# A change to a kernel

A Trainium2 kernel in Tile. Each change is traced through the code before it is run; then its result is given, and at the end why.

## The inputs

From the reference program:

~~~python
D_MODEL = 1024
BATCH = 1
SEQ = 256
DEPTH = 1
GLA_HEADS = 4
GLA_DK = 128
GLA_DV = 128
GLA_RANK = 16
GLA_TAU = 16.0
GLA_CHUNK = 16
DIL_PATTERNS = ((128, 1), (512, 4), (2048, 16))
DIL_GROUPS = 3
DIL_HEADS = 4
DIL_DH = 128
DIL_BLOCK = 128
N_GROUPS = 4
EXPERTS_PER_GROUP = 8
N_EXPERTS = N_GROUPS * EXPERTS_PER_GROUP
TOP_K = 2
D_EXPERT = 512
MOE_BLOCK = 128
EPS = 1e-6
GLA_QK_W = GLA_HEADS * GLA_DK
GLA_V_W = GLA_HEADS * GLA_DV
DIL_W = DIL_HEADS * DIL_DH
SPLIT_SIZES = (GLA_QK_W, GLA_QK_W, GLA_V_W, GLA_V_W, GLA_RANK) + (DIL_W,) * (3 * DIL_GROUPS)
IN_COLS = sum(SPLIT_SIZES)
SPLIT_POINTS = tuple(int(v) for v in np.cumsum(SPLIT_SIZES)[:-1])
ALIBI_SLOPES = tuple(2.0 ** (-8.0 * (i + 1) / (DIL_GROUPS * DIL_HEADS)) for i in range(DIL_GROUPS * DIL_HEADS))
DEPTH_2 = 2
N_MEM = 256
NORM_EPS = 1e-6
A_HEAD_DIM = 64
A_WIDTH = D_MODEL // 2
A_HEADS = A_WIDTH // A_HEAD_DIM
A_DECAY_LORA = 64
A_ICLR_LORA = 64
A_GATE_LORA = 128
A_GN_EPS = 64e-5
X_HEADS = 4
def setup_inputs(seed=0):
    out = dict(first_inputs(seed))
    for name, value in second_inputs(seed + 1).items():
        if name != "x":
            out[name + "_2"] = value
    return out
def setup_inputs(seed=0):
    import zlib
    import numpy as np
    out = dict(_drawn_inputs(seed))
    spreads = {}
    factors = {'dil_q_norm_g': 7.616,
     'dil_k_norm_g': 8.0,
     'b_branch_gate': 8.0,
     'b_router_group': 8.0,
     'b_router_expert': 2.797,
     'mem_norm_w_2': 8.0,
     'final_norm_w_2': 8.308,
     'norm_cross_w_2': 8.0,
     'rwkv_w2_2': 7.256,
     'rwkv_k_k_2': 3.857,
     'rwkv_k_a_2': 2.73,
     'rwkv_ln_w_2': 7.967,
     'rwkv_ln_b_2': 7.074,
     'ret_ln_w_2': 7.362,
     'diff_lq1_2': 8.0,
     'diff_lk1_2': 4.355,
     'diff_lq2_2': 64.0,
     'diff_lk2_2': 7.924,
     'diff_ln_w_2': 6.826,
     'norm_mlp_w_2': 3.11}
    for name, (base, spread) in spreads.items():
        noise = np.random.default_rng([zlib.crc32(name.encode()), seed]).standard_normal(out[name].shape)
        drawn = base * np.exp(spread * noise) if base else spread * noise
        out[name] = jnp.asarray(drawn.astype(out[name].dtype))
    for name, factor in factors.items():
        out[name] = (out[name] * factor).astype(out[name].dtype)
    return out
~~~

## The kernel

This version passes the check below. Parts that the changes do not touch are left out, as marked.

~~~python
import math
from contextlib import ExitStack, contextmanager
import numpy as np
import concourse.bass as bass
import concourse.tile as tile
from concourse import mybir
import concourse._compat as _compat
def _warn_once_fixed(msg, *args, **kwargs):
    kwargs.pop("level", None)
_compat.warn_once_per_call_stack = _warn_once_fixed
_compat.log.warn_once_per_call_stack = _warn_once_fixed
try:
# ... lines 13 to 20 left out
OP = mybir.AluOpType
AX = mybir.AxisListType
PSUM = bass.MemoryType.PSUM
EPS = 1e-6
# ... lines 25 to 37 left out
        same = s // blk == q // blk
# ... lines 39 to 92 left out
class K:
    def __init__(s, nc, tc, I, ctx, ring=3):
        s.nc, s.tc, s.I = nc, tc, I
# ... lines 96 to 98 left out
        s.cst = ctx.enter_context(tc.tile_pool(name="cst", bufs=1))
        s.ringp = ctx.enter_context(tc.tile_pool(name="ring", bufs=ring))
        s.cvp = ctx.enter_context(tc.tile_pool(name="cv", bufs=4))
        s.smp = ctx.enter_context(tc.tile_pool(name="sm", bufs=2))
        s.mmp = ctx.enter_context(tc.tile_pool(name="mm", bufs=4, space=PSUM))
        s.psp = ctx.enter_context(tc.tile_pool(name="ps", bufs=4, space=PSUM))
    @contextmanager
    def phase(s, name, t4):
        with s.tc.tile_pool(name=name, bufs=1, reuse_waits="tile") as s.ph:
# ... lines 108 to 110 left out
            with s.tc.tile_pool(name=name + "t", bufs=t4, reuse_waits="tile") as s.t4p:
                yield
    def t4(s, shape, dt=F32, name="t4"):
        return s.t4p.tile([128] + list(shape), dt, name=name, tag="t4", padded_shape=None)
    def small(s, n, name="sml", dt=F32, p=128, bufs=None):
        return s.smp.tile([p, n], dt, name=name, tag="s_" + name, bufs=bufs)
    def one(s, n, name, dt=F32):
        return s.ph.tile([128, n], dt, name=name, tag="o_" + name)
    def mm(s, shape, name="mm"):
        return s.mmp.tile([128] + list(shape), F32, name=name, tag="mm")
    def ps(s, shape, name="ps"):
        return s.psp.tile([128] + list(shape), F32, name=name, tag="ps")
# ... lines 123 to 127 left out
    def pieces(s, w, cols=None):
        kc = w.shape[1]
        lo, hi = cols or (0, w.shape[2])
        c = min(hi - lo, 512)
        step = 512 // c
        return [(k0, min(step, kc - k0), n0, c) for k0 in range(0, kc, step) for n0 in range(lo, hi, c)]
    def split_piece(s, w, k0, nk, n0, c):
        hi = s.cvp.tile([128, nk, c], F32R, name="whi", tag="whi")
        lo = s.cvp.tile([128, nk, c], F32R, name="wlo", tag="wlo")
# ... lines 137 to 148 left out
    def split(s, src, name, scale=1.0):
        hi = s.t4(list(src.shape[1:]), F32R, name + "h")
        lo = s.t4(list(src.shape[1:]), F32R, name + "l")
        s.nc.scalar.mul(hi, src, scale)
        if scale == 1.0:
            s.nc.vector.tensor_sub(lo, src, hi.bitcast(F32))
        else:
            s.nc.vector.scalar_tensor_tensor(lo.rearrange("p a b -> p (a b)"), src.rearrange("p a b -> p (a b)"), scale,
                                             hi.bitcast(F32).rearrange("p a b -> p (a b)"),
                                             op0=OP.mult, op1=OP.subtract)
        return hi, lo
# ... lines 160 to 164 left out
    def tok_steps(s, aT, w, out, ks=None, start=True, stop=True):
        kc = w.shape[1]
        ks = range(kc) if ks is None else ks
        for k0, nk, _, hi, lo in s.split_chunks(w, ks=ks):
            for m in range(2):
                for k in range(k0, k0 + nk):
                    xh, xl = aT[k]
                    ms = slice(m * 128, m * 128 + 128)
# ... lines 173 to 177 left out
        for k0, nk, _, hi, lo in s.split_chunks(w):
# ... lines 179 to 220 left out
    def rsqrt(s, ss, n, div, eps=EPS):
        v = s.small(n, "rv", bufs=4)
        s.nc.vector.tensor_scalar(v, ss, 1.0 / div, eps, op0=OP.mult, op1=OP.add)
        r = s.small(n, "rs", bufs=4)
        s.nc.gpsimd.tensor_tensor(r, v, s.mhalf[:, :n], op=OP.pow)
        return r
    def stat(s):
        return s.small(4, "ss")
    def square(s, ss, x, half):
        nc = s.nc
        hs = slice(half * 512, half * 512 + 512)
# ... lines 232 to 243 left out
    def feat_half(s, x, h, gcol, name, tiles=None):
        nc = s.nc
        hi, lo = tiles or [s.cst.tile([128, 4, 256], F32R, name=f"{name}{a}", tag=f"aT{h}{a}") for a in "hl"]
        for kk in range(0, 4, 2):
            p = s.ps([2, 256], "tp")
# ... lines 249 to 261 left out
    def norm_T(s, x, gcol, name):
        rs = s.norm_scale(x)
# ... lines 264 to 286 left out
    def scaled(s, p, n, row, scale=None):
# ... lines 288 to 300 left out
        s.ident, s.par, s.par2 = pk[:, 0:128], pk[:, 128:128 + NP1], pk[:, 128 + NP1:]
# ... lines 302 to 323 left out
    def gla(s, aT, win):
# ... lines 325 to 371 left out
        for m in range(2):
            p6[m] = s.ps([4, 128], "p6")
            for h in range(4):
                hs = slice(h * 128, h * 128 + 128)
# ... lines 376 to 378 left out
            for h in range(4):
                hs = slice(h * 128, h * 128 + 128)
# ... lines 381 to 416 left out
        on = s.t4([2, 4, 128], name="on")
        for m in range(2):
            p = s.mm([4, 128], "po")
            for h in range(4):
                hs = slice(h * 128, h * 128 + 128)
# ... lines 422 to 427 left out
            p = s.ps([2, 256], "tp")
# ... lines 429 to 433 left out
        hi, lo = s.split(oT, "goT")
        return [(hi[:, h], lo[:, h]) for h in range(4)]
    def head_scale(s, out, p, nh):
# ... lines 437 to 441 left out
        nc.vector.tensor_reduce(sq, j, axis=AX.X, op=OP.add)
        rs = s.rsqrt(sq, nh, e)
# ... lines 444 to 451 left out
            t = s.ps([2, 256], "tp")
# ... lines 453 to 469 left out
    def dilated(s, aT, win, before_softmax):
# ... lines 471 to 507 left out
        nc.vector.tensor_reduce(mx, mxg, axis=AX.X, op=OP.max, negate=True)
# ... lines 509 to 522 left out
        for h in range(4):
            po = s.mm([256], "dpo")
            hs = slice(h * 128, h * 128 + 128)
            for g in range(3):
# ... lines 527 to 534 left out
                nc.tensor.matmul(po[:, 128:], vs[g][:, 1, hs], pT[:, 2], start=False, stop=(g == 2),
                                 skip_group_check=True)
# ... lines 537 to 539 left out
    def part1(s, x, nx):
        nc = s.nc
        I = s.I
# ... lines 543 to 551 left out
        for half in range(2):
# ... lines 553 to 557 left out
            pg = s.proj_feat(gT, wg)
# ... lines 559 to 567 left out
            hi, lo = s.split(gates[0], "mg", 0.5)
# ... lines 569 to 577 left out
        s.before = s.moec[:, 32:160]
# ... lines 579 to 583 left out
        nc.vector.tensor_reduce(mx, v, axis=AX.X, op=OP.max)
# ... lines 585 to 589 left out
        nc.vector.tensor_reduce(ix, c, axis=AX.X, op=OP.min)
# ... lines 591 to 594 left out
    def route(s, x, nx):
# ... lines 596 to 601 left out
        rs, xT = nx["rs"], nx["aT"]
# ... lines 603 to 627 left out
        nc.vector.tensor_reduce(gs, ge, axis=AX.X, op=OP.add)
# ... lines 629 to 667 left out
    def at(s, i, shape, dt=F32, name="at"):
# ... lines 669 to 689 left out
    def expert(s, xe, gu, wd):
        nc = s.nc
        pg = s.ps([2, 128], "pgu")
# ... lines 693 to 704 left out
        py = s.ps([256], "py")
# ... lines 706 to 725 left out
        I = s.I
# ... lines 727 to 744 left out
    def moe(s, x, routed, tab, nx):
# ... lines 746 to 774 left out
        for r in range(4):
            rs = slice(256 * r, 256 * r + 256)
# ... lines 777 to 788 left out
        nc.vector.tensor_reduce(nov, cmp, axis=AX.X, op=OP.add)
# ... lines 790 to 813 left out
    def overflow(s, x, xh, xl, gw, pos, tab):
        nc = s.nc
        I = s.I
        dt, di = tab
        n = nc.values_load(di[0:1, 1:2], min_val=0, max_val=16)
        with s.tc.For_i(0, n, 1) as b:
# ... lines 820 to 848 left out
            for r in range(4):
# ... lines 850 to 853 left out
                rs = slice(256 * r, 256 * r + 256)
                nc.vector.tensor_add(x[:, :, rs], x[:, :, rs], po)
    def load_p2_consts(s):
# ... lines 857 to 865 left out
        s.rwc = b[:, 0:962]
        s.spare = b[:, 1024:2048]
        s.omm = b[:, 962:976]
        nc.vector.tensor_scalar(s.omm, s.par2[:, 56:70], -1.0, 1.0, op0=OP.mult, op1=OP.add)
    def shifted(s, z, f0, dst, nf, Mt):
        nc = s.nc
        nc.vector.memset(Mt[:, :, 0:1], 0.0)
        for f in range(nf):
            c = f0 + f
            nc.scalar.activation(Mt[:, f, 1:257], z[:, f], AF.Copy, scale=s.par2[:, 56 + c:57 + c])
            nc.vector.scalar_tensor_tensor(dst[:, f], z[:, f], s.omm[:, c:c + 1], Mt[:, f, 0:256],
                                           op0=OP.mult, op1=OP.add)
    def rwkv(s, aT, row, win, more):
        nc = s.nc
        par = s.par2
        kt = lambda i, shape, name: s.keep.tile([128] + shape, F32, name=name, tag="mT" + ("0h", "0l", "1h", "1l")[i])
        big = lambda name: s.t4([4, 256], name=name)
        fm = lambda t: t.rearrange("p f t -> p (f t)")
# ... lines 884 to 890 left out
        s.cum64 = s.ph.tile([128, 3, 128], F32R, name="cum64")
        nc.scalar.copy(s.cum64, s.cumf.rearrange("p (a b) -> p a b", a=3))
# ... lines 893 to 910 left out
        for m in range(2):
# ... lines 912 to 915 left out
            nc.scalar.copy(sh[:, m], d)
# ... lines 917 to 919 left out
        for b in range(2):
            p = s.ps([2, 256], "pa")
            for q in range(2):
# ... lines 923 to 925 left out
                nc.scalar.activation(aG[:, f], p[:, q], AF.Sigmoid, bias=par[:, 70 + f:71 + f])
        nc.scalar.activation(sgd, low[:, 1], AF.Sigmoid)
        g = kt(0, [4, 256], "gG")
        for b in range(2):
            p = s.ps([2, 256], "pg")
# ... lines 931 to 933 left out
            nc.scalar.copy(g[:, 2 * b:2 * b + 2], p)
        cdec = -math.exp(-0.5)
        E = [kt(1, [4, 256], "E0")] + [big(f"E{i}") for i in range(1, 4)]
        for m in range(2):
            ms = slice(m * 128, m * 128 + 128)
            for f in range(4):
                fs = slice(f * 128, f * 128 + 128)
# ... lines 941 to 943 left out
                for i in range(3):
                    nc.scalar.activation(E[i][:, f, ms], p[:, i], AF.Exp, scale=cdec)
                nc.scalar.activation(E[3][:, f, ms], p[:, 0], AF.Exp, scale=-cdec)
                if f % 2:
                    s.pump()
        pl = s.ph.tile([128, 4, 4], F32, name="plast")
        nc.vector.tensor_copy(pl, E[0][:, :, 63:256:64])
        s.finish()
        km = big("km")
        for f in range(4):
            nc.vector.tensor_scalar(km[:, f], aG[:, f], 1.0, par[:, 78 + f:79 + f], op0=OP.subtract, op1=OP.mult)
        nc.vector.scalar_tensor_tensor(fm(km), fm(km), 1.0, fm(k), op0=OP.add, op1=OP.mult)
        r = big("rr")
        def put_r():
            for f in range(4):
                nc.vector.tensor_mul(AR[f // 2][:, f % 2, :, 1], r[:, f].rearrange("p (m t) -> p m t", m=2),
                                     E[0][:, f].rearrange("p (m t) -> p m t", m=2))
            for f in range(4):
                nc.vector.scalar_tensor_tensor(r[:, f], r[:, f], par[:, 82 + f:83 + f], km[:, f],
                                               op0=OP.mult, op1=OP.mult)
        AR = [kt(2 + i, [2, 2, 2, 128], "AR") for i in range(2)]
        mixed(0, 0, r, put_r)
        ksq = s.t4([4, 256], name="ksq")
        for f in range(4):
            nc.scalar.activation(ksq[:, f], k[:, f], AF.Square, scale=par[:, 74 + f:75 + f])
        s.pump(2)
        pss = s.ps([2, 8], "pss")
        hi2 = s.rwc[:, 960:962]
# ... lines 972 to 975 left out
        kss = s.small(16, "kss")
        nc.vector.tensor_scalar(kss, pss.rearrange("p m h -> p (m h)"), 1e-24, None, op0=OP.max)
        krs = s.small(16, "krs")
# ... lines 979 to 981 left out
        for m in range(2):
            nc.tensor.transpose(prt[:8, m * 128:m * 128 + 128], krs[:, 8 * m:8 * m + 8], s.ident)
        krT = s.ph.tile([8, 256], F32, name="krT")
# ... lines 985 to 987 left out
        for b in range(2):
# ... lines 989 to 992 left out
            for q in range(2):
                f = 2 * b + q
                nc.vector.scalar_tensor_tensor(kn[:, f], k[:, f], par[:, 74 + f:75 + f], p[:, q],
                                               op0=OP.mult, op1=OP.mult)
        for b in range(2):
            bs = slice(2 * b, 2 * b + 2)
            for q in range(2):
                f = 2 * b + q
                nc.vector.scalar_tensor_tensor(AR[b][:, q, :, 0], E[1][:, f].rearrange("p (m t) -> p m t", m=2), -1.0,
                                               kn[:, f].rearrange("p (m t) -> p m t", m=2), op0=OP.mult, op1=OP.mult)
        nc.vector.tensor_mul(fm(kn), fm(kn), fm(aG))
        Bt = big("Bt")
        nc.vector.tensor_mul(fm(Bt), fm(kn), fm(E[3]))
        Bh = big("Bh")
        nc.gpsimd.tensor_mul(fm(Bh), fm(kn), fm(E[2]))
        s.pump()
        TT = [s.t4([8, 128], name="TT") for _ in range(2)]
        for b in range(2):
            for h in range(2):
                hp = slice(64 * h, 64 * h + 64)
                p = s.ps([2, 2, 128], "ptt")
                for q in range(2):
                    for m in range(2):
                        nc.tensor.matmul(p[:, q, m], Bt[hp, 2 * b + q, m * 128:m * 128 + 128], AR[b][hp, q, m, 0],
                                         start=True, stop=True)
                for q in range(2):
                    u = 4 * q + 2 * h
                    nc.vector.tensor_mul(TT[b][:, u:u + 2], p[:, q],
                                         s.rwc[:, 0:128][:, None, :].to_broadcast([128, 2, 128]))
# ... lines 1022 to 1024 left out
        Kt = big("Kt")
        nc.vector.tensor_mul(fm(Kt), fm(km), fm(E[3]))
        Kh = big("Kh")
        nc.gpsimd.tensor_mul(fm(Kh), fm(km), fm(E[2]))
# ... lines 1029 to 1031 left out
        tok = {}
        def token_major(name, src):
            t = tok[name] = s.t4([2, 512], name="tk" + name)
            for m in range(2):
                p = s.ps([512], "ptk")
                for f in range(4):
                    nc.tensor.transpose(p[:, f * 128:f * 128 + 128], src[:, f, m * 128:m * 128 + 128], s.ident)
                nc.scalar.copy(t[:, m], p)
        s.pump(3)
        token_major("B", Bh)
        token_major("K", Kh)
        inv = s.spare.rearrange("p (a c t) -> p a c t", a=4, c=16)
        TB, XB, pr = inv[:, 0], inv[:, 1:3], inv[:, 3]
# ... lines 1045 to 1048 left out
        for j in range(15):
            col = XB[:, 0, 0:j + 1, j:j + 1].to_broadcast([128, j + 1, 15 - j])
            tb = TB[:, j:j + 1, j + 1:].to_broadcast([128, j + 1, 15 - j])
            rest = XB[:, 0, 0:j + 1, j + 1:]
            nc.gpsimd.tensor_mul(pr[:, 0:j + 1, j + 1:], col, tb)
            nc.gpsimd.tensor_add(rest, rest, pr[:, 0:j + 1, j + 1:])
# ... lines 1055 to 1064 left out
        m16, m32 = s.rwc[:, 512:640], s.rwc[:, 640:768]
        for q in range(2):
            for lev in range(2):
                mk = (m16, m32)[lev][:, None, :].to_broadcast([128, 4, 128])
# ... lines 1069 to 1073 left out
                    z = s.t4([4, 128], name="xz")
                    nc.vector.tensor_mul(z, p, mk)
                    pt = s.ps([4, 128], "pxt")
                    for u in us:
                        nc.tensor.matmul(pt[:, u - u0], z[:, u - u0], XX[0][q][:, u], start=True, stop=True)
                    if lev == 0:
                        px = s.ps([4, 128], "px")
                        for u in us:
                            nc.tensor.matmul(px[:, u - u0], XX[0][q][:, u], z[:, u - u0], start=True, stop=True)
                        nc.vector.tensor_add(XX[1][q][:, u0:u0 + 4], XX[1][q][:, u0:u0 + 4], px)
                    nc.vector.tensor_add(XX[0][q][:, u0:u0 + 4], XX[0][q][:, u0:u0 + 4], pt)
                    s.pump(2)
        s.finish()
        token_major("V", v)
        for b in range(2):
            p = s.ps([2, 256], "pbo")
            nc.tensor.matmul(p, s.rwc[:, 768:896], r[:, 2 * b:2 * b + 2], start=True, stop=True)
            nc.vector.tensor_mul(v[:, 2 * b:2 * b + 2], v[:, 2 * b:2 * b + 2], p)
# ... lines 1092 to 1217 stand in the diff
        for m in range(2):
            nc.vector.tensor_scalar(rope[:, m], s.rope[:, m], rs[:, m:m + 1], None, op0=OP.mult)
        R = {}
        def put_rotated(name, scale):
            def put(p):
                o = s.t4([2, 8, 2, 32], name="ro")
                t = s.t4([2, 8, 2, 32], name="rt")
                for m in range(2):
                    x = p[m].rearrange("p (h a k) -> p h a k", h=8, a=2)
                    cos = rope[:, m, 0:1].to_broadcast([128, 8, 32])
                    sin = rope[:, m, 1:2].to_broadcast([128, 8, 32])
                    nc.vector.tensor_mul(o[:, m, :, 0], x[:, :, 0], cos)
                    nc.vector.tensor_mul(o[:, m, :, 1], x[:, :, 0], sin)
                    nc.vector.tensor_mul(t[:, m, :, 0], x[:, :, 1], sin)
                    nc.vector.tensor_mul(t[:, m, :, 1], x[:, :, 1], cos)
                    nc.vector.tensor_sub(o[:, m, :, 0], o[:, m, :, 0], t[:, m, :, 0])
                    nc.vector.tensor_add(o[:, m, :, 1], o[:, m, :, 1], t[:, m, :, 1])
                out = R[name] = s.t4([4, 256], name="retqk")
                for b in range(2):
                    pt = s.ps([2, 256], "tp")
                    for q in range(2):
                        f = 2 * b + q
                        for m in range(2):
                            nc.tensor.transpose(pt[:, q, m * 128:m * 128 + 128],
                                                o[:, m].rearrange("p h a k -> p (h a k)")[:, f * 128:f * 128 + 128],
                                                s.ident)
                    nc.scalar.mul(out[:, 2 * b:2 * b + 2], pt, scale)
            return put
        def put_v(p):
            v = R["v"] = s.t4([2, 512], name="retv")
            for m in range(2):
                nc.scalar.activation(v[:, m], p[m], AF.Copy, scale=rs[:, m:m + 1])
        def put_g(p):
            sg = R["g"] = s.scaled(p, 4, row)
# ... lines 1252 to 1256 left out
        return R
    def retention(s, R):
        nc = s.nc
        q, k, v, sg = R["q"], R["k"], R["v"], R["g"]
        dmat = [s.t4([4, 256], name="dmat") for _ in range(2)]
        for b in range(2):
            nc.gpsimd.dma_start(dmat[b], s.I["dmat"][:, b * 1024:b * 1024 + 1024].rearrange("p (h i) -> p h i", h=4))
        po = [s.mm([8, 64], "rpo") for _ in range(2)]
        for h in range(8):
            hp = slice(64 * (h % 2), 64 * (h % 2) + 64)
            f = h // 2
            p = s.mm([384], "prs")
            nc.tensor.matmul(p[:, 0:256], k[hp, f, 0:128], q[hp, f], start=True, stop=True)
            nc.tensor.matmul(p[:, 256:384], k[hp, f, 128:256], q[hp, f, 128:256], start=True, stop=True)
            sc = s.cvp.tile([128, 384], F32, name="rsc", tag=("whi", "wlo")[h % 2])
            nc.vector.tensor_mul(sc[:, 0:256], p[:, 0:256], dmat[h // 4][:, h % 4])
            nc.vector.tensor_mul(sc[:, 256:384], p[:, 256:384], dmat[h // 4][:, h % 4, 0:128])
            hs = slice(h * 64, h * 64 + 64)
            nc.tensor.matmul(po[0][:, h], sc[:, 0:128], v[:, 0, hs], start=True, stop=True, skip_group_check=True)
            nc.tensor.matmul(po[1][:, h], sc[:, 128:256], v[:, 0, hs], start=True, stop=False, skip_group_check=True)
            nc.tensor.matmul(po[1][:, h], sc[:, 256:384], v[:, 1, hs], start=False, stop=True, skip_group_check=True)
        on = s.t4([2, 8, 64], name="ron")
        for m in range(2):
            s.head_scale(on[:, m], po[m], 8)
        oT = s.t4([4, 256], name="roT")
        for b in range(2):
            p = s.mm([2, 256], "tp")
            for q in range(2):
                f = 2 * b + q
                for m in range(2):
                    nc.tensor.transpose(p[:, q, m * 128:m * 128 + 128],
                                        on[:, m].rearrange("p h v -> p (h v)")[:, f * 128:f * 128 + 128], s.ident)
            for q in range(2):
                f = 2 * b + q
                nc.vector.scalar_tensor_tensor(oT[:, f], p[:, q], s.par2[:, 94 + f:95 + f], sg[:, f],
                                               op0=OP.mult, op1=OP.mult)
        hi, lo = s.split(oT, "roT")
        return [(hi[:, f], lo[:, f]) for f in range(4)]
    def add_proj(s, x, aT, w, nx, early=()):
        late = [k for k in range(8) if k not in early]
        ws, po = [], []
        for half in range(2):
            ws.append(s.load(w[:, half * 512:half * 512 + 512]))
            po.append([s.mm([512], "pt") for _ in range(2)])
            if early:
                for _ in s.tok_steps(aT, ws[half], po[half], early, True, False):
                    pass
            else:
                s.add_half(x, aT, ws[half], po[half], late, nx, half, early)
        if early:
            yield
            for half in range(2):
                s.add_half(x, aT, ws[half], po[half], late, nx, half, early)
    def add_half(s, x, aT, w, po, ks, nx, half, early):
        hs = slice(half * 512, half * 512 + 512)
        for _ in s.tok_steps(aT, w, po, ks, not early, True):
            pass
        for m in range(2):
            s.nc.vector.tensor_add(x[:, m, hs], x[:, m, hs], po[m])
        s.ready(nx, x, half)
    def hybrid(s, x, cur, nx):
        win = s.I["hyb_w_in_2"][0]
        aT, rs = cur["aT"], cur["rs"]
# ... lines 1320 to 1331 stand in the diff
        xm = [s.t4([1024], name="mem") for _ in range(2)]
        ss = s.small(2, "mss")
        for m in range(2):
            nc.scalar.dma_start(xm[m], s.I["mem_2"][0, m * 128:m * 128 + 128])
            j = s.t4([1024], name="junk")
            nc.scalar.activation(j, xm[m], AF.Square, accum_out=ss[:, m:m + 1])
        rs = s.rsqrt(ss, 2, 1024)
        for m in range(2):
            nc.vector.tensor_scalar(xm[m], xm[m], rs[:, m:m + 1], None, op0=OP.mult)
        s.mT = []
        for h in range(2):
            tiles = [s.keep.tile([128, 4, 256], F32R, name=f"mT{h}{a}") for a in "hl"]
            s.mT += s.feat_half(xm, h, s.par2[:, 0:8], "mem", tiles)
    def mem_kv(s, l, i, w):
        nc = s.nc
        d = s.tc.dram_tile([128] + ([4, 256] if i < 2 else [2, 512]), F32, name="spill")
        s.kv[l].append(d)
        for b in range(2):
            p = s.ps([2, 256], "pkv")
            done = s.pre.pop(id(w), (None, []))[1]
            for j, pc in enumerate(s.pieces(w, (256 * b, 256 * b + 256))):
                k0, nk, _, hi, lo = done[j] if j < len(done) else s.split_piece(w, *pc)
                for k in range(k0, k0 + nk):
                    xh, xl = s.mT[k]
                    for f in range(2):
                        fs = slice(f * 128, f * 128 + 128)
                        if i < 2:
                            s.mm3(p[:, f], hi[:, k - k0, fs], lo[:, k - k0, fs], xh, xl, k == 0 and f == 0, k == 7)
                        else:
                            s.mm3(p[:, f], xh[:, fs], xl[:, fs], hi[:, k - k0], lo[:, k - k0],
                                  k == 0 and f == 0, k == 7)
                yield
            t = s.keep.tile([128, 2, 256], F32, name="mkv", tag="mkv")
            nc.scalar.copy(t, p)
            nc.gpsimd.dma_start(d[:, 2 * b:2 * b + 2] if i < 2 else d[:, :, 256 * b:256 * b + 256], t)
    def unspill(s, ds):
        out = []
        for i, d in enumerate(ds):
            t = s.ph.tile([128] + list(d.shape[1:]), F32, name="kv", tag=f"kv{i}")
            s.nc.sync.dma_start(t, d)
            out.append(t)
        return out
    def xattn(s, x, l, kT, v, cur, nx):
        nc = s.nc
        aT, rs = cur["aT"], cur["rs"]
        q = [s.t4([4, 256], name="xq") for _ in range(2)]
        P = [s.t4([4, 256], name="xP") for _ in range(2)]
        mx = s.small(8, "xmx")
        den = s.small(8, "xden")
        rd = s.small(8, "xrd")
        oh = [s.t4([4, 256], F32R, name="xoh") for _ in range(2)]
        ol = [s.t4([4, 256], F32R, name="xol") for _ in range(2)]
        for half in range(2):
# ... lines 1385 to 1387 left out
            for h in (2 * half, 2 * half + 1):
                for m in range(2):
# ... lines 1390 to 1394 left out
                    nc.vector.tensor_reduce(mx[:, i:i + 1], ps, axis=AX.X, op=OP.max, negate=True)
                    nc.vector.tensor_mul(mx[:, i:i + 1], mx[:, i:i + 1], rs[:, m:m + 1])
                    nc.scalar.activation(P[m][:, h], ps, AF.Exp, bias=mx[:, i:i + 1], scale=rs[:, m:m + 1],
# ... lines 1398 to 1400 left out
        for h in range(4):
            pt = s.ps([2, 256], "tp")
            for c in range(2):
                for m in range(2):
                    nc.tensor.transpose(pt[:, c, m * 128:m * 128 + 128], P[m][:, h, c * 128:c * 128 + 128], s.ident)
            pT = s.t4([2, 256], name="xpT")
            nc.scalar.copy(pT, pt)
            po = s.ps([2, 256], "pxo")
            for d in range(2):
                ds = slice((h % 2) * 256 + d * 128, (h % 2) * 256 + d * 128 + 128)
                for c in range(2):
                    nc.tensor.matmul(po[:, d], v[h // 2][:, c, ds], pT[:, c], start=(c == 0), stop=(c == 1))
            hs = slice(2 * (h % 2), 2 * (h % 2) + 2)
            o1, o2 = oh[h // 2][:, hs], ol[h // 2][:, hs]
            nc.scalar.copy(o1, po)
            nc.vector.tensor_sub(o2, po, o1.bitcast(F32))
        list(s.add_proj(x, [(oh[c // 4][:, c % 4], ol[c // 4][:, c % 4]) for c in range(8)], s.I["xattn_w_o_2"][l], nx))
    def mlp(s, x, l, cur, nx):
        nc = s.nc
        aT = cur["aT"]
        rs2 = s.small(2, "rs2")
        nc.vector.tensor_mul(rs2, cur["rs"], cur["rs"])
        acc = [[s.mm([512], "macc") for _ in range(2)] for _ in range(2)]
        def first(j):
            p = s.proj_feat(aT, s.load(s.I["mlp_w1_2"][l][:, j * 512:j * 512 + 512]), pool="ps")
            r = s.t4([4, 256], name="mr")
            for b in range(2):
                bs = slice(2 * b, 2 * b + 2)
                nc.scalar.activation(r[:, bs], p[b], AF.Relu)
                nc.vector.scalar_tensor_tensor(r[:, bs], p[b], 0.0, r[:, bs], op0=OP.max, op1=OP.mult)
            return s.split(r, "ma")
        def second(j, hi, lo):
            w = s.load(s.I["mlp_w2_2"][l][j * 512:j * 512 + 512])
            for k0, nk, n0, wh, wl in s.split_chunks(w, j == 7):
                for m in range(2):
                    ms = slice(m * 128, m * 128 + 128)
                    for k in range(k0, k0 + nk):
                        s.mm3(acc[m][n0 // 512], hi[:, k, ms], lo[:, k, ms], wh[:, k - k0], wl[:, k - k0],
# ... lines 1439 to 1444 left out
        for half in range(2):
            hs = slice(half * 512, half * 512 + 512)
            for m in range(2):
                nc.vector.scalar_tensor_tensor(x[:, m, hs], acc[m][half], rs2[:, m:m + 1], x[:, m, hs],
                                               op0=OP.mult, op1=OP.add)
            s.ready(nx, x, half)
    def diff_bias(s):
        nc = s.nc
        rb = s.ph.tile([32, 8], F32, name="rb")
        nc.gpsimd.dma_start(rb, s.I["rel_bias_2"])
        bk = s.ph.tile([32, 256], F32, name="bk")
        nc.gpsimd.dma_start(bk, s.I["bucket"])
        fl = s.ph.tile([128, 128], F32, name="fl")
# ... lines 1458 to 1460 left out
        E = s.ph.tile([8, 384], F32, name="bE")
# ... lines 1462 to 1465 left out
        D = s.ph.tile([128, 8, 256], F32, name="bD")
        for blk in range(2):
            src = bass.AP(tensor=d.tensor, offset=d.offset + 129 - 128 * blk, ap=[[1, 128], [384, 8], [1, 128]])
            H = s.t4([8, 128], name="bH")
            nc.gpsimd.dma_start(H, src)
            for h0 in range(0, 8, 4):
                p = s.ps([4, 128], "pbH")
                for h in range(4):
                    nc.tensor.matmul(p[:, h], H[:, h0 + h], fl, start=True, stop=True)
                nc.scalar.copy(D[:, h0:h0 + 4, blk * 128:blk * 128 + 128], p)
        return D
    def diff(s, x, D, cur, nx):
        nc = s.nc
        I = s.I
        lam_init = 0.8 - 0.6 * math.exp(-0.3)
        win = I["diff_w_in_2"][0]
        lv = s.ph.tile([128, 4, 64], F32, name="lv")
        for i, n in enumerate(("diff_lq1_2", "diff_lk1_2", "diff_lq2_2", "diff_lk2_2")):
            nc.gpsimd.dma_start(lv[:, i], I[n].to_broadcast([128, 64]))
        ls = s.small(2, "ls")
        lj = s.ph.tile([128, 64], F32, name="lj")
        for i in range(2):
            nc.vector.tensor_mul(lj, lv[:, 2 * i], lv[:, 2 * i + 1])
            nc.vector.tensor_reduce(ls[:, i:i + 1], lj, axis=AX.X, op=OP.add)
        nc.scalar.activation(ls, ls, AF.Exp)
        nlam = s.ph.tile([128, 1], F32, name="nlam")
        nc.vector.tensor_sub(nlam, ls[:, 1:2], ls[:, 0:1])
        nc.vector.tensor_scalar(nlam, nlam, lam_init, None, op0=OP.subtract)
        aT, rs = cur["aT"], cur["rs"]
        row = s.tokens_row(rs)
        qk = []
        for i in range(2):
            t = []
            for half in range(2):
                c = i * 1024 + half * 512
                t.append(s.scaled(s.proj_feat(aT, s.load(win[:, c:c + 512])), 4, row, 0.125 if i == 0 else None))
            qk.append(t)
        q, k = qk
        v = [s.t4([1024], name="dfv") for _ in range(2)]
        for half in range(2):
            p = s.proj_tok(aT, s.load(win[:, 2048 + half * 512:2560 + half * 512]))
            for m in range(2):
                nc.scalar.activation(v[m][:, half * 512:half * 512 + 512], p[m], AF.Copy, scale=rs[:, m:m + 1])
        po = [[s.mm([4, 128], "dfo") for _ in range(2)] for _ in range(2)]
        for h in range(8):
            P = []
            mx = s.small(4, "fmx")
            den = s.small(4, "fden")
            for c in range(2):
                cp = slice(64 * c, 64 * c + 64)
                p = s.ps([384], "pds")
                qh, kh = q[h // 4][cp, h % 4], k[h // 4][cp, h % 4]
# ... lines 1518 to 1520 left out
                for m, (sl, bl) in enumerate(((slice(0, 128), slice(128, 256)), (slice(128, 384), slice(0, 256)))):
                    i = 2 * c + m
                    nc.vector.tensor_tensor_reduce(L[:, sl], D[:, h, bl], p[:, sl], op0=OP.add, op1=OP.max,
                                                   scale=1.0, scalar=-3e38, accum_out=mx[:, i:i + 1])
                P.append(L)
            nc.vector.tensor_scalar(mx, mx, -1.0, None, op0=OP.mult)
            for c in range(2):
                for m, sl in enumerate((slice(0, 128), slice(128, 384))):
                    i = 2 * c + m
                    nc.scalar.activation(P[c][:, sl], P[c][:, sl], AF.Exp, bias=mx[:, i:i + 1],
                                         accum_out=den[:, i:i + 1])
            rd = s.small(4, "frd")
            nc.vector.reciprocal(rd, den)
            nc.vector.tensor_scalar(rd[:, 2:4], rd[:, 2:4], nlam, None, op0=OP.mult)
            for m, sl in enumerate((slice(0, 128), slice(128, 384))):
                nc.vector.tensor_scalar(P[1][:, sl], P[1][:, sl], rd[:, 2 + m:3 + m], None, op0=OP.mult)
                nc.vector.scalar_tensor_tensor(P[0][:, sl], P[0][:, sl], rd[:, m:m + 1], P[1][:, sl],
                                               op0=OP.mult, op1=OP.add)
            pt = s.ps([3, 128], "tp")
            for i in range(3):
                nc.tensor.transpose(pt[:, i], P[0][:, i * 128:i * 128 + 128], s.ident)
            pT = s.t4([3, 128], name="dfT")
            nc.scalar.copy(pT, pt)
            hs = slice(h * 128, h * 128 + 128)
            o0, o1 = po[0][h // 4], po[1][h // 4]
            nc.tensor.matmul(o0[:, h % 4], pT[:, 0], v[0][:, hs], start=True, stop=True, skip_group_check=True)
            nc.tensor.matmul(o1[:, h % 4], pT[:, 1], v[0][:, hs], start=True, stop=False, skip_group_check=True)
            nc.tensor.matmul(o1[:, h % 4], pT[:, 2], v[1][:, hs], start=False, stop=True, skip_group_check=True)
        oT = []
        gl = s.small(1, "gl")
        nc.vector.tensor_scalar(gl, s.par2[:, 98:99], 1.0 - lam_init, None, op0=OP.mult)
        for hh in range(2):
            on = s.t4([2, 4, 128], name="don")
            for m in range(2):
                s.head_scale(on[:, m], po[m][hh], 4)
            hi = s.t4([4, 256], F32R, "dfh")
            lo = s.t4([4, 256], F32R, "dfl")
            for b in range(2):
                p = s.ps([2, 256], "tp")
# ... lines 1560 to 1576 left out
    def build(s, out):
        nc, tc, I = s.nc, s.tc, s.I
# ... lines 1579 to 1586 left out
        with tc.tile_pool(name="keep", bufs=1, reuse_waits="tile") as s.keep:
# ... lines 1588 to 1590 left out
            with tc.tile_pool(name="ringb", bufs=4, reuse_waits="tile") as s.ringb:
# ... lines 1592 to 1610 left out
def packed(i):
# ... lines 1612 to 1628 left out
    rwc = t.pop("rwc")
# ... lines 1630 to 1651 left out
    arrays, I = {}, {}
    for n, a in given.items():
        arrays[f"in_{n}_dram"] = a
        I[n] = nc.dram_tensor(f"in_{n}_dram", a.shape, mybir.dt.from_np(a.dtype), kind="ExternalInput").ap()
# ... lines 1656 to 1660 left out
~~~

## The check

Each version is built for the chip and then run in the instruction-level simulator with its race detector on. The run must end, and the outputs must be finite and agree with the reference within bounds. A version can fail by a data race, a semaphore race, a deadlock, NaN or inf, wrong values, a read of memory that it has not written, or a refusal by the build. The simulator fills memory that was never written with NaN and refuses most reads of bytes that still belong to an earlier tile. Tile gives a tile its slot at its first write; tiles of one tag take their slots in the order in which the code first writes them, while other ready work may be reordered; a deadlock over slots is found when the kernel is built. The race detector takes semaphore waits and drains, with what follows from them, as order. Queue order serves between TensorE's matmuls and transposes, except in the row-tile case below; on another engine it does not order a compute instruction's write after an earlier compute instruction's read, whatever the distance. It also counts as data races, when nothing orders them, two engines on one PSUM bank and 32-partition quadrant, reads included; two matmuls from different row tiles of one tiling mode into one bank and quadrant; and two Pool instructions in which different Q7 cores both read or both write the same 16 partitions, the cores being counted from each operand's start partition. A wait on an engine's compute instruction covers its earlier compute instructions. Most reads of SBUF or PSUM bytes last written under another tensor's name are refused, padding included.

## Change 1, to the kernel above

~~~diff
--- before.py
+++ after.py
@@ -1092,126 +1092,126 @@
         Y = s.spare.rearrange("p (m h v) -> p m h v", m=2, h=8)
         Rp = kt(1, [4, 256], "Rp")
         mk3 = s.rwc[:, 128:512]
-        ZU = []
-        for f in range(4):
+        hps = [slice(0, 64), slice(64, 128)]
+        out = []
+        Hs = [s.ph.tile([128, 3, 2, 64], F32, name=f"Ht{i}") for i in range(2)]
+        for H in Hs:
+            nc.gpsimd.memset(H, 0.0)
+        def unit(f):
             hh, q = f // 2, f % 2
             us = slice(4 * q, 4 * q + 4)
-            pool = s.ps
+            hs = [slice(f * 128 + 64 * h, f * 128 + 64 * h + 64) for h in range(2)]
             SC = []
             for h in range(2):
-                hp = slice(64 * h, 64 * h + 64)
                 sc = s.at(2 * q + h, [2, 384], name="SC")
                 for m in range(2):
                     ms = slice(m * 128, m * 128 + 128)
-                    p = pool([384], "psr")
-                    nc.tensor.matmul(p[:, 0:128], Bt[hp, f, ms], AR[hh][hp, q, m, 1], start=True, stop=True)
-                    nc.tensor.matmul(p[:, 128:384], Kt[hp, f, ms], AR[hh][hp, q, m].rearrange("p a t -> p (a t)"),
-                                     start=True, stop=True)
+                    p = s.ps([384], "psr")
+                    nc.tensor.matmul(p[:, 0:128], Bt[hps[h], f, ms], AR[hh][hps[h], q, m, 1], start=True, stop=True)
+                    nc.tensor.matmul(p[:, 128:384], Kt[hps[h], f, ms],
+                                     AR[hh][hps[h], q, m].rearrange("p a t -> p (a t)"), start=True, stop=True)
                     nc.vector.tensor_mul(sc[:, m], p, mk3)
                 SC.append(sc)
+            yield
             rh = TT[hh][:, us].rearrange("p (h m) k -> p h m k", h=2)
-            p = pool([2, 2, 128], "pmv")
+            p = s.ps([2, 2, 128], "pmv")
             for m in range(2):
                 nc.tensor.transpose(p[:, :, m, 0:64], AR[hh][:, q, m, 0], s.ident)
             for m in range(2):
                 for h in range(2):
-                    nc.tensor.matmul(p[:, h, m, 64:128], SC[h][:, m, 128:256],
-                                     tok["V"][:, m, f * 128 + h * 64:f * 128 + h * 64 + 64], start=True, stop=True)
+                    nc.tensor.matmul(p[:, h, m, 64:128], SC[h][:, m, 128:256], tok["V"][:, m, hs[h]],
+                                     start=True, stop=True)
             nc.scalar.copy(rh, p)
-            p = pool([2, 2, 128], "pzu")
+            yield
+            p = s.ps([2, 2, 128], "pzu")
             for h in range(2):
                 for m in range(2):
                     nc.tensor.matmul(p[:, h, m], XX[0][hh][:, 4 * q + 2 * h + m], rh[:, h, m], start=True, stop=True)
             zu = XX[1][hh][:, us].rearrange("p (h m) k -> p h m k", h=2)
             nc.scalar.copy(zu, p)
-            ZU.append(zu)
-            p = pool([512], "prp")
+            yield
+            ps = [s.ps([3, 64], "pHa"), s.ps([2, 64], "pHb")]
+            for c in range(3):
+                m, cp, p = c // 2, hps[c % 2], ps[c % 2]
+                for h in range(2):
+                    nc.tensor.matmul(p[hps[h], c // 2], tok["B"][cp, m, hs[h]], zu[cp, h, m, 64:128], start=True,
+                                     stop=False, skip_group_check=True)
+                    nc.tensor.matmul(p[hps[h], c // 2], tok["K"][cp, m, hs[h]], tok["V"][cp, m, hs[h]], start=False,
+                                     stop=True, skip_group_check=True)
+                    if c:
+                        nc.tensor.matmul(p[hps[h], c], zu[cp, h, m, 0:64], tok["B"][cp, m, hs[h]],
+                                         start=True, stop=True, skip_group_check=True)
+            H = Hs[f % 2]
+            for h in range(2):
+                nc.scalar.copy(H[hps[h], 0:3:2, h], ps[0][hps[h], 0:2])
+                nc.vector.tensor_copy(H[hps[h], 1, h], ps[1][hps[h], 0])
+            G = s.ph.tile([128, 2, 64], F32, name="Gt", tag="Gt", bufs=2)
+            for c in (1, 2):
+                nc.vector.scalar_tensor_tensor(G[:, c - 1], s.rwc[:, 896:960], pl[:, f, c:c + 1], ps[c % 2][:, c],
+                                               op0=OP.mult, op1=OP.add)
+            p = s.ps([512], "prp")
             pr = p[:, 0:256].rearrange("p (m t) -> p m t", m=2)
             py = p[:, 256:512].rearrange("p (m h v) -> p m h v", m=2, h=2)
             for h in range(2):
                 for m in range(2):
-                    nc.tensor.matmul(pr[64 * h:64 * h + 64, m], zu[:, h, m, 0:64],
-                                     SC[h][:, m, 0:128], start=True, stop=True, skip_group_check=True)
-            nc.vector.tensor_add(Rp[:, f].rearrange("p (m t) -> p m t", m=2), pr, AR[hh][:, q, :, 1])
+                    nc.tensor.matmul(pr[hps[h], m], zu[:, h, m, 0:64], SC[h][:, m, 0:128], start=True, stop=True,
+                                     skip_group_check=True)
             for m in range(2):
                 for h in range(2):
-                    hs = slice(f * 128 + h * 64, f * 128 + h * 64 + 64)
                     nc.tensor.matmul(py[:, m, h], SC[h][:, m, 0:128], zu[:, h, m, 64:128], start=True, stop=False,
                                      skip_group_check=True)
-                    nc.tensor.matmul(py[:, m, h], SC[h][:, m, 256:384], tok["V"][:, m, hs], start=False, stop=True,
+                    nc.tensor.matmul(py[:, m, h], SC[h][:, m, 256:384], tok["V"][:, m, hs[h]], start=False, stop=True,
                                      skip_group_check=True)
-            nc.scalar.copy(Y[:, :, 2 * f:2 * f + 2], py)
-        St = None
-        for c in range(3):
-            m, cp = c // 2, slice(64 * (c % 2), 64 * (c % 2) + 64)
-            hps = [slice(64 * (h % 2), 64 * (h % 2) + 64) for h in range(8)]
-            ph = s.ps([4, 64], "pH")
-            for h in range(8):
-                hs = slice(h * 64, h * 64 + 64)
-                nc.tensor.matmul(ph[hps[h], h // 2], tok["B"][cp, m, hs], ZU[h // 2][cp, h % 2, m, 64:128],
-                                 start=True, stop=False, skip_group_check=True)
-                nc.tensor.matmul(ph[hps[h], h // 2], tok["K"][cp, m, hs], tok["V"][cp, m, hs], start=False,
-                                 stop=True, skip_group_check=True)
-            H = s.ph.tile([128, 4, 64], F32, name="Ht", tag="Ht", bufs=2)
-            nc.scalar.copy(H, ph)
-            if c:
-                G = s.ph.tile([128, 4, 64], F32, name="Gt", tag="Gt", bufs=2)
-                pg = s.ps([4, 64], "pG")
-                for h in range(8):
-                    nc.tensor.matmul(pg[hps[h], h // 2], ZU[h // 2][cp, h % 2, m, 0:64],
-                                     tok["B"][cp, m, h * 64:h * 64 + 64], start=True, stop=True, skip_group_check=True)
-                for f in range(4):
-                    nc.vector.scalar_tensor_tensor(G[:, f], s.rwc[:, 896:960], pl[:, f, c:c + 1], pg[:, f],
-                                                   op0=OP.mult, op1=OP.add)
-                pn = s.ps([4, 64], "pS")
-                for h in range(8):
-                    nc.tensor.matmul(pn[hps[h], h // 2], G[hps[h], h // 2], St[hps[h], h // 2], start=True, stop=True,
-                                     skip_group_check=True)
-                nc.vector.tensor_add(H, H, pn)
-            St = H
-            n = c + 1
-            rows = slice(64 * (n % 2), 64 * (n % 2) + 64)
-            for a in range(2):
-                p = s.ps([4, 64], "pRS")
-                for f in range(4):
-                    hp = hps[a]
-                    nc.tensor.matmul(p[rows, f], Rp[hp, f, 64 * n:64 * n + 64], St[hp, f], start=True, stop=True,
-                                     skip_group_check=True)
-                yv = Y[rows, n // 2, a:8:2]
-                nc.vector.tensor_add(yv, yv, p[rows])
-        yield
-        yn = []
-        mean = s.small(16, "ymean")
-        var = s.small(16, "yvar")
-        for m in range(2):
-            ms = slice(8 * m, 8 * m + 8)
-            nc.vector.tensor_reduce(mean[:, ms], Y[:, m], axis=AX.X, op=OP.add)
-            nc.vector.tensor_scalar(mean[:, ms], mean[:, ms], 1.0 / 64, None, op0=OP.mult)
-            y = s.t4([8, 64], name="yc")
-            nc.vector.tensor_sub(y, Y[:, m], mean[:, ms, None].to_broadcast([128, 8, 64]))
-            j = s.t4([8, 64], name="yj")
-            nc.scalar.activation(j, y, AF.Square)
-            nc.vector.tensor_reduce(var[:, ms], j, axis=AX.X, op=OP.add)
-            yn.append(y)
-        rs = s.rsqrt(var, 16, 64, 64e-5)
-        for m in range(2):
-            nc.vector.tensor_mul(yn[m], yn[m], rs[:, 8 * m:8 * m + 8, None].to_broadcast([128, 8, 64]))
-        yT = s.t4([4, 256], name="yT")
-        for b in range(2):
-            p = s.ps([2, 256], "tp")
-            for q in range(2):
-                for m in range(2):
-                    f = 2 * b + q
-                    nc.tensor.transpose(p[:, q, m * 128:m * 128 + 128],
-                                        yn[m].rearrange("p h v -> p (h v)")[:, f * 128:f * 128 + 128], s.ident)
-            for q in range(2):
-                f = 2 * b + q
-                nc.scalar.activation(yT[:, f], p[:, q], AF.Identity, bias=par[:, 90 + f:91 + f],
-                                     scale=par[:, 86 + f:87 + f])
-        nc.vector.tensor_add(fm(yT), fm(yT), fm(v))
-        nc.vector.tensor_mul(fm(yT), fm(yT), fm(g))
-        hi, lo = s.split(yT, "ry")
-        yield [(hi[:, f], lo[:, f]) for f in range(4)]
+            nc.vector.tensor_add(Rp[:, f].rearrange("p (m t) -> p m t", m=2), pr, AR[hh][:, q, :, 1])
+            y = Y[:, :, 2 * f:2 * f + 2]
+            nc.scalar.copy(y, py)
+            yield
+            p = s.ps([512], "pS")
+            pr = p[:, 0:256].rearrange("p (m h v) -> p m h v", m=2, h=2)
+            for c in range(3):
+                if c:
+                    pn = p[:, 192 + 64 * c:256 + 64 * c]
+                    for h in range(2):
+                        nc.tensor.matmul(pn[hps[h]], G[hps[h], c - 1], H[hps[h], c - 1, h], start=True, stop=True,
+                                         skip_group_check=True)
+                    for h in range(2):
+                        nc.vector.tensor_add(H[hps[h], c, h], H[hps[h], c, h], pn[hps[h]])
+                n = c + 1
+                nc.tensor.matmul(pr[hps[n % 2], n // 2].rearrange("p h v -> p (h v)"), Rp[:, f, 64 * n:64 * n + 64],
+                                 H[:, c].rearrange("p h v -> p (h v)"), start=True, stop=True, skip_group_check=True)
+                yield
+            nc.vector.tensor_add(y[64:128, 0], y[64:128, 0], pr[64:128, 0])
+            nc.vector.tensor_add(y[:, 1], y[:, 1], pr[:, 1])
+            mean = s.small(4, "ymean")
+            var = s.small(4, "yvar")
+            hv = lambda a: a.rearrange("p (m h) -> p m h", m=2)
+            nc.vector.tensor_reduce(hv(mean), y, axis=AX.X, op=OP.add)
+            nc.vector.tensor_scalar(mean, mean, 1.0 / 64, None, op0=OP.mult)
+            nc.vector.tensor_sub(y, y, hv(mean)[:, :, :, None].to_broadcast([128, 2, 2, 64]))
+            p = s.ps([2, 2, 64], "psq")
+            nc.scalar.activation(p, y, AF.Square)
+            nc.vector.tensor_reduce(hv(var), p, axis=AX.X, op=OP.add)
+            yield
+            rs = s.rsqrt(var, 4, 64, 64e-5)
+            nc.vector.tensor_mul(y, y, hv(rs)[:, :, :, None].to_broadcast([128, 2, 2, 64]))
+            p = s.ps([256], "tp")
+            for m in range(2):
+                nc.tensor.transpose(p[:, m * 128:m * 128 + 128], y[:, m].rearrange("p h v -> p (h v)"), s.ident)
+            yield
+            if not f:
+                out.extend([s.t4([4, 256], name="yT"), s.t4([4, 256], F32R, name="ryh"), s.t4([4, 256], F32R, name="ryl")])
+            yT, hi, lo = (a[:, f] for a in out)
+            nc.scalar.activation(yT, p, AF.Identity, bias=par[:, 90 + f:91 + f], scale=par[:, 86 + f:87 + f])
+            nc.vector.tensor_add(yT, yT, v[:, f])
+            nc.vector.tensor_mul(yT, yT, g[:, f])
+            nc.scalar.copy(hi, yT)
+            nc.vector.tensor_sub(lo, yT, hi.bitcast(F32))
+        run = [unit(f) for f in range(4)]
+        for step in range(16):
+            for f in reversed(range(4)):
+                if step >= 2 * f:
+                    next(run[f], None)
+        yield [(out[1][:, f], out[2][:, f]) for f in range(4)]
     def ret_inputs(s, aT, rs, row, win):
         nc = s.nc
         rope = s.ph.tile([128, 2, 2, 32], F32, name="rope")
@@ -1320,12 +1320,10 @@
         row = s.tokens_row(rs)
         R = {}
         mix = s.rwkv(aT, row, win, lambda: R.update(r=s.ret_inputs(aT, rs, row, win)))
-        next(mix)
-        yb = s.retention(R["r"])
-        pairs = [None] * 4 + yb
+        ya = next(mix)
+        pairs = ya + s.retention(R["r"])
         out = s.add_proj(x, pairs, s.I["hyb_w_out_2"][0], nx, early=[4, 5, 6, 7])
         next(out)
-        pairs[0:4] = next(mix)
         list(out)
     def mem_norm(s):
         nc = s.nc
~~~

### Trace

1. The diff, hunk by hunk.
 - Setup: `hps` becomes two slices. `Hs` is two `ph` tiles [128,3,2,64], zeroed on gpsimd. The loop over f becomes the generator `unit(f)`.
 - SC, `pmv` and `pzu`: the same matmuls, now with yields between them.
 - State: `pHa` [3,64] and `pHb` [2,64] in tag `ps`, `G` [128,2,64] with bufs=2, then `prp`.
 - Recurrence: one bank `pS` per unit, held over three yields, with a K=128 matmul against `H[:, c]`.
 - Norm: per unit, in place on `Y`, squares in PSUM `psq`, a transpose in `tp`, results in shared `yT`, `ryh`, `ryl`.
 - Driver: 16 steps, unit f starting at step 2f, f reversed.
 - `hybrid`: `ya = next(mix)`, with no second `next`.

2. Do all units finish? The yields come after SC, rh, zu and the y copy, three in the c loop, after `psq`, and after `tp`: nine yields, ten calls (segments 0 to 9). Unit f runs at steps 2f to 2f+9. Unit 3 runs at steps 6 to 15, and `range(16)` ends at 15. Unit 0's later calls hit `next(run[f], None)`. Every unit completes, so all four slices of `out` are written.

3. Indices of `pHa`/`pHb`.
 - c=0: `ps[0]`, index 0, rows 0:64.
 - c=1: `ps[1]`, index 0, rows 64:128; the G product at index 1 of 2.
 - c=2: `ps[0]`, index 1, rows 0:64; the G product at index 2 of 3.

 G reads `ps[c % 2][:, c]`, which is index 1 of `pHb` and index 2 of `pHa`; both h halves are written. The copy `H[hps[h], 0:3:2, h]` takes c=0 and 2 from `ps[0][..., 0:2]`, and the vector copy takes c=1. Everything is in bounds and matched.

4. Row tiles in those banks. Could two row tiles meet in one bank and quadrant? `pHa` is written only with `cp` = 0:64 and `pHb` only with 64:128. In `pS`, the `pn` matmul for h=0 uses rows 0:64 into partitions 0:64, and h=1 uses rows 64:128 into 64:128, so the quadrants differ. The `pr` matmul has K=128, which has only one row tile in its mode. No pair of the kind the check names remains.

5. Accumulation bits. The Trainium skill's PSUM page says a starting matmul clears bits, not data, over bank and written quadrants. In `pHa` each B product (start) is followed at once by its K product (stop), before the next start. The `py` pairs do likewise. `pr` and `pn` in `pS` are single start+stop matmuls. No open group loses its bits.

6. Is the block-diagonal product right? `H[:, c]` has head 0's state in partitions 0:64, column block 0, and head 1's in 64:128, block 1. The rest comes from `nc.gpsimd.memset(H, 0.0)`, and no later line writes off the diagonal. So `Rp[:, f, 64n:64n+64]` transposed, times this, gives each head its own product. n=1 lands in rows 64:128 of m=0, n=2 in rows 0:64 of m=1, n=3 in rows 64:128 of m=1. The adds read `pr[64:128, 0]` and `pr[:, 1]`, exactly the written parts. `pn` occupies columns 256:320 and 320:384, clear of `pr` in 0:256. The recurrence adds `G[c-1]` transposed times `H[c-1]`, as in the old `pn`.

7. Reuse of `H`, `G` and SC across units.
 - H0: unit 0 last reads it in segment 6 (step 6); unit 2 writes it in segment 3 (step 7).
 - H1: last read at step 8, written at step 9.
 - `Gt`: at most two live, as unit 2 takes it at step 7 after unit 0's last read at step 6.
 - `s.at(2*q+h)`: unit 0's SC is last read at step 3, and unit 2 takes 0 and 1 at step 4; unit 1 ends at step 5, and unit 3 takes 2 and 3 at step 6.

 Code order is therefore right, and the tracked accesses carry the waits. `ymean`, `yvar` have two slots, and their lives span at most two steps, with units two steps apart.

8. The four `ps` slots, the main suspicion. `pS` lives through segments 4 to 7 and `tp` through 8 to 9. At step 7, unit 2's segment 3 finds pS0 and pS1 live; `pHa` and `pHb` make four, and both are read out before `prp`. At step 9 the order is unit 3, 2, 1, 0. Live on entry are pS1 (adds later this step), pS2, and tp0 (read in unit 0's segment 9, later this step). `pHa` is the fourth, and `pHb` needs a fifth. Is that a deadlock?

9. Following step 9. A slot frees when pS1's readers are done: `nc.vector.tensor_add(y[64:128, 0], ...)` and `nc.vector.tensor_add(y[:, 1], ...)` of unit 1. Their inputs are the `pr` matmuls of steps 6 to 8 and a y copy from step 5; neither needs `pHb` or any later `ps` tile. First writes within a tag keep code order, and other ready work may move ahead. So these adds can go first, pS1 is released and `pHb` takes its slot. tp0's reader needs only a t4 slot for `yT`, a second way out. `prp` then waits for `pHa` or `pHb`, whose readers need H1 and a `Gt` slot, both free since step 8. `psq` of unit 1 comes after `prp` in tag order, and nothing in unit 3's segment 3 depends on it. The cycle does not close.

10. Remaining steps. At step 10 pS3 joins pS2, and tp1 comes after it; tp0 is gone. Step 8 has pS1, pS2 and briefly one more. These fit.

11. t4 slots. `yT`, `ryh`, `ryl` are first written at step 9, after unit 3's segment 3, which is the last user of `tok`, `XX` and `zu`. Retention then carries two held tiles, `ryh` and `ryl`, beside its R tiles and `dmat`. The old code held `v` there and later took `yc`, `yj` and three outputs. Before the units, `Bt`, `Kt`, two `TT`, three `tok`, `r` and the R tiles coexist, which exceeds the new demand. The t4 size is in lines left out, but no growth of the peak shows.

12. Space in `ph`. Before: Ht 2 x 1024 bytes plus Gt 2 x 1024 = 4096. After: 2 x 1536 plus 2 x 512 = 4096. No growth.

13. Operand legality. `nc.scalar.activation(p, y, AF.Square)` writes fp32 into PSUM, legal by the Trainium skill's PSUM page, and the reduce has one PSUM input. `H` and `pn` in the add share start partition 0 or 64. G's STT has one PSUM input. The y patterns have three free dimensions, within the layout. Pool touches only the full-partition memset and small `pow`, never PSUM.

14. Bank collisions. `pHa` is read by scalar and vector, `pS` by vector while TensorE writes, and `psq` is written by scalar then read by vector. These are accesses to one tile each, so the per-bank tracking orders them. Across tiles, the slot release waits for all accessors.

15. Values of the norm. The mean and variance reduce the innermost 64, into `hv(...)` of shape [128,2,2]; 1/64 and 64e-5 stay. `y[:, m]` is a contiguous 128 columns, and its transpose lands in columns m*128. Bias 90+f and scale 86+f, then `+ v[:, f]`, `* g[:, f]`, and the hi/lo split match the old sequence. `ya` holds four pairs, and with retention's four they fill indices 0 to 7; `early=[4..7]` still names retention.

16. Weighing. No fault was found. The riskiest place is step 9's fifth `ps` tile; it is closed by unit 1's `tensor_add` on pS1, which is ready without it. Next is the zero background of `H`, closed by the memset. The forecast is a pass, with leftover risk in slot scheduling.

Verdict before the run: it passes the check (chance of passing: 84 in 100).

### Result

The version passed the check.

## Why change 1 passed

A near version failed with a data race:

~~~text
PsumBankConflict: PSUM bank conflict (core 0): PE WRITE(pHG_9020) and the earlier PE WRITE(pHG_9020) both use PSUM bank 6, partitions 0-31, and nothing orders them: the earlier instruction is PE instruction #5355 and engine PE is only synchronized with PE instructions through #5347. PSUM collision: two Tensor Engine matmuls from different row tiles (stationary operands at SBUF partitions 0 and 64, tiling mode 64x64) write the same PSUM bank quadrant (partitions 0-63 and 0-63) without ordering. The PE array runs different row tiles of one tiling mode concurrently; on trn2 this is NRT error 1004 (PSUM_COLLISION) at 4 or more fp32 columns per matmul and silently wrong sums at 1-2 columns.
[cut]
~~~

From that version to this one:

~~~diff
--- before.py
+++ after.py
@@ -1095,4 +1095,7 @@
         hps = [slice(0, 64), slice(64, 128)]
         out = []
+        Hs = [s.ph.tile([128, 3, 2, 64], F32, name=f"Ht{i}") for i in range(2)]
+        for H in Hs:
+            nc.gpsimd.memset(H, 0.0)
         def unit(f):
             hh, q = f // 2, f % 2
@@ -1128,20 +1131,22 @@
             nc.scalar.copy(zu, p)
             yield
-            p = s.ps([5, 64], "pHG")
+            ps = [s.ps([3, 64], "pHa"), s.ps([2, 64], "pHb")]
             for c in range(3):
-                m, cp = c // 2, hps[c % 2]
+                m, cp, p = c // 2, hps[c % 2], ps[c % 2]
                 for h in range(2):
-                    nc.tensor.matmul(p[hps[h], c], tok["B"][cp, m, hs[h]], zu[cp, h, m, 64:128], start=True, stop=False,
-                                     skip_group_check=True)
-                    nc.tensor.matmul(p[hps[h], c], tok["K"][cp, m, hs[h]], tok["V"][cp, m, hs[h]], start=False,
+                    nc.tensor.matmul(p[hps[h], c // 2], tok["B"][cp, m, hs[h]], zu[cp, h, m, 64:128], start=True,
+                                     stop=False, skip_group_check=True)
+                    nc.tensor.matmul(p[hps[h], c // 2], tok["K"][cp, m, hs[h]], tok["V"][cp, m, hs[h]], start=False,
                                      stop=True, skip_group_check=True)
                     if c:
-                        nc.tensor.matmul(p[hps[h], 2 + c], zu[cp, h, m, 0:64], tok["B"][cp, m, hs[h]], start=True,
-                                         stop=True, skip_group_check=True)
-            H = s.ph.tile([128, 3, 64], F32, name="Ht", tag="Ht", bufs=2)
-            nc.scalar.copy(H, p[:, 0:3])
+                        nc.tensor.matmul(p[hps[h], c], zu[cp, h, m, 0:64], tok["B"][cp, m, hs[h]],
+                                         start=True, stop=True, skip_group_check=True)
+            H = Hs[f % 2]
+            for h in range(2):
+                nc.scalar.copy(H[hps[h], 0:3:2, h], ps[0][hps[h], 0:2])
+                nc.vector.tensor_copy(H[hps[h], 1, h], ps[1][hps[h], 0])
             G = s.ph.tile([128, 2, 64], F32, name="Gt", tag="Gt", bufs=2)
-            for c in range(2):
-                nc.vector.scalar_tensor_tensor(G[:, c], s.rwc[:, 896:960], pl[:, f, c + 1:c + 2], p[:, 3 + c],
+            for c in (1, 2):
+                nc.vector.scalar_tensor_tensor(G[:, c - 1], s.rwc[:, 896:960], pl[:, f, c:c + 1], ps[c % 2][:, c],
                                                op0=OP.mult, op1=OP.add)
             p = s.ps([512], "prp")
@@ -1168,11 +1173,11 @@
                     pn = p[:, 192 + 64 * c:256 + 64 * c]
                     for h in range(2):
-                        nc.tensor.matmul(pn[hps[h]], G[hps[h], c - 1], H[hps[h], c - 1], start=True, stop=True,
+                        nc.tensor.matmul(pn[hps[h]], G[hps[h], c - 1], H[hps[h], c - 1, h], start=True, stop=True,
                                          skip_group_check=True)
-                    nc.vector.tensor_add(H[:, c], H[:, c], pn)
+                    for h in range(2):
+                        nc.vector.tensor_add(H[hps[h], c, h], H[hps[h], c, h], pn[hps[h]])
                 n = c + 1
-                for h in range(2):
-                    nc.tensor.matmul(pr[hps[n % 2], n // 2, h], Rp[hps[h], f, 64 * n:64 * n + 64], H[hps[h], c],
-                                     start=True, stop=True, skip_group_check=True)
+                nc.tensor.matmul(pr[hps[n % 2], n // 2].rearrange("p h v -> p (h v)"), Rp[:, f, 64 * n:64 * n + 64],
+                                 H[:, c].rearrange("p h v -> p (h v)"), start=True, stop=True, skip_group_check=True)
                 yield
             nc.vector.tensor_add(y[64:128, 0], y[64:128, 0], pr[64:128, 0])
~~~

The change could most easily have broken where matmuls with 64-row operands at SBUF partitions 0 and 64 write the same output partitions.

The near version put all chunks in one bank, `p = s.ps([5, 64], "pHG")`. For one h, chunk 0 contracts over partitions 0:64 and chunk 1 over 64:128, and both write `p[hps[h], ...]`. The message reports two PE writes to `pHG_9020`, row tiles 0 and 64, both on partitions 0-63. It names no source lines, so chunks 0 and 1 at h=0 are the likely pair.

The rule comes from the message and the Trainium skill's PSUM page: different row tiles of one tiling mode may not write one bank and quadrant unordered. Queue order does not help.

This version uses `m, cp, p = c // 2, hps[c % 2], ps[c % 2]`. `pHa` takes only rows 0:64 (c=0, 2) and `pHb` only 64:128 (c=1).

The near version's `pr` had the same hazard, with h=0 and h=1 both writing `pr[hps[n % 2], n // 2, h]`. The printed part of the message does not report it. It is now one K=128 matmul against `H[:, c]`, kept exact by `nc.gpsimd.memset(H, 0.0)`. The `pn` pair writes different partition halves.

In the kernel before the change, a fresh `pH` and `pG` per chunk, and a separate `pRS` tile per `a`, gave the same protection.

On a chip. No chip run of this version is shown, and a pass in the simulator leaves that open.

The trace in hindsight. The forecast was right. Step 4 decided it: it splits `pHa` and `pHb` by contraction rows, separates the `pn` halves and notes K=128 for `pr`. Step 6 supports it with the zero background.

Step 10 is false in "Step 8 has pS1, pS2 and briefly one more": unit 0's `tp` is first written in that loop step and held into step 9, as trace step 8 itself counts, and unit 3's `pzu` also passes through before `pS2`.

Step 11 rests on left-out lines for the `t4` slot count; its claim that the earlier peak exceeds the new demand was a guess. The pass settles that doubt, and the fifth-slot doubt of steps 8 and 9, for the build.

To carry over. When a rewrite merges several 64-row matmuls into one PSUM tile, list for each the start partition of its contraction rows and its output partitions; two different row tiles of one tiling mode, when nothing orders them, need different banks or quadrants, or one full-K matmul with a zeroed off-diagonal.
